# A change to a kernel

A Trainium2 kernel in raw Bass. Each change is traced through the code before it is run; then its result is given, and at the end why.

## The inputs

From the reference program:

~~~python
D_MODEL = 1024
BATCH = 1
SEQ = 256
DEPTH = 1
D_MIX = D_MODEL
D_MLSTM = D_MIX // 2
D_DIFF = D_MIX - D_MLSTM
ML_HEADS = 4
ML_HD = D_MLSTM // ML_HEADS
CONV_W = 4
CHUNK = 128
DA_HEADS = 4
DA_VD = D_DIFF // DA_HEADS
DA_QD = DA_VD // 2
Q_BLOCK = 128
REL_BUCKETS = 32
REL_MAX_DIST = 128
N_GROUPS = 4
EXP_PER_GROUP = 8
N_EXPERTS = N_GROUPS * EXP_PER_GROUP
TOP_K_FINE = 2
D_FF_EXP = 512
EPS = 1e-6
SUBLN_EPS = 1e-5
IN_COLS = 3 * D_MLSTM + 3 * D_DIFF
DEPTH_2 = 2
PLE_DIM = 256
D_FF = 2816
ROPE_THETA = 10000.0
RET_THETA = 10000.0
N_NORMS = 7
A_HEADS = 4
A_DK = 128
A_DV = 128
A_CHUNK = 64
B_Q_HEADS = 8
B_KV_HEADS = 2
B_HEAD_DIM = 64
B_WINDOW = 128
B_BLOCK = 128
C_HEADS = 4
C_DK = 256
C_DV = 512
C_CHUNK = 128
N_EVEN = (DEPTH_2 + 1) // 2
N_ODD = DEPTH_2 // 2
A_KW = A_HEADS * A_DK
A_VW = A_HEADS * A_DV
B_QW = B_Q_HEADS * B_HEAD_DIM
B_KW = B_KV_HEADS * B_HEAD_DIM
EVEN_IN = 2 * A_KW + 2 * A_VW + B_QW + 2 * B_KW
EVEN_OUT = A_VW + B_QW
C_KW = C_HEADS * C_DK
def setup_inputs(seed=0):
    out = dict(first_inputs(seed))
    for name, value in second_inputs(seed + 1).items():
        if name != "x":
            out[name + "_2"] = value
    return out
def setup_inputs(seed=0):
    import zlib
    import numpy as np
    out = dict(_drawn_inputs(seed))
    spreads = {}
    factors = {'b_rg': 3.401,
     'b_re': 3.521,
     'hgrn_lb_2': 6.872,
     'conv_b': 5.058,
     'm_norm_g': 3.312,
     'm_skip': 12.664,
     'da_norm_g': 2.976,
     'norm2_g': 2.815}
    for name, (base, spread) in spreads.items():
        noise = np.random.default_rng([zlib.crc32(name.encode()), seed]).standard_normal(out[name].shape)
        drawn = base * np.exp(spread * noise) if base else spread * noise
        out[name] = __import__('jax').numpy.asarray(drawn.astype(out[name].dtype))
    for name, factor in factors.items():
        out[name] = (out[name] * factor).astype(out[name].dtype)
    return out
~~~

## The kernel

This version passes the check below. Parts that the changes do not touch are left out, as marked.

~~~python
from contextlib import ExitStack
import numpy as np
import concourse.bass as bass
from concourse import mybir
ALU = mybir.AluOpType
ACT = mybir.ActivationFunctionType
F32 = mybir.dt.float32
F32R = mybir.dt.float32r
I32 = mybir.dt.int32
AX = mybir.AxisListType.X
P = 128
T = 256
NT = T // P
D = 1024
KC = D // P
# ... lines 16 to 39 left out
    return np.concatenate(parts, axis=1)
# ... lines 41 to 81 left out
def two_block_kernel(nc, a, out):
# ... lines 83 to 86 left out
    with ctx:
# ... lines 88 to 90 left out
        def sig(name):
            if name not in signals:
                signals[name] = ctx.enter_context(nc.semaphore(name))
            return signals[name]
# ... lines 95 to 104 left out
        scr = sb("scr", [P, 2048])
# ... lines 106 to 110 left out
        sm = sb("sm", [P, 176])
        nrounds_i = sb("nrounds_i", [1, 8], I32)
        acc = ctx.enter_context(nc.psum_tensor("acc", [P, 4, 512], F32))
# ... lines 114 to 116 left out
        def cst(name):
            c0, n = COLS[name]
            if name in ALWAYS_NAMES:
                return cA[:, c0:c0 + n]
            return cB[:, c0:c0 + n]
        ident = cst("ident")
        rd = ah[:, :, :].bitcast(F32)
        pF = arena[:, 0:5120]
        F_C, F_V, F_Z, F_Q, F_K = 0, 1024, 2048, 3072, 4096
# ... lines 126 to 179 left out
        rope = ((arena[:, 7168:7424], arena[:, 7680:7936], arena[:, 7168:7424], arena[:, 7424:7680]),
# ... lines 181 to 183 left out
        junk = arena[:, 4096:6144].rearrange("p (t d) -> p t d", t=NT)
        diag = arena[:, 6144:6400].rearrange("p (t n) -> p t n", t=NT)
        sg = arena[:, 0:2048].rearrange("p (t d) -> p t d", t=NT)
# ... lines 187 to 200 left out
        UB, n = {}, 0
# ... lines 202 to 217 left out
            def more(self, name, n=1):
                self.seen[name] = self.seen.get(name, 0) + n
                self.eng.wait_ge(sig(name), self.seen[name])
            def passed(self, name, n=1):
                self.seen[name] = self.seen.get(name, 0) + n
        def turned_at(c, t0=0, t1=T):
            bank = (pw[:, 0, :], pw[:, 1, :], pw[:, 2, :], pw[:, 2, :], pw[:, 3, :], pw[:, 3, :], acc[:, 1, :], acc[:, 1, :])[c]
# ... lines 225 to 230 left out
        def plain_turned(t, c):
            bank = (acc[:, c // 4, :], pw[:, c // 4, :])[t]
# ... lines 233 to 236 left out
        def _(sp):
            w = Waits(sp)
            def load(ep, u, src, it=0, shape="p k n -> p (k n)"):
# ... lines 240 to 244 left out
                dst = raw[:, slot, :].rearrange("p (k n) -> p k n", k=k)
# ... lines 246 to 253 left out
            def expert_unit(n, x, dst_slot=None, landed="m_landed"):
# ... lines 255 to 263 left out
                dst = space.rearrange("p (k n) -> p k n", k=src.shape[1])
# ... lines 265 to 341 left out
            for t in range(NT):
                for half in range(2):
                    sp.wait_ge(sig("out_ready"), 2 * t + half + 1)
                    part = slice(half * 512, (half + 1) * 512)
# ... lines 346 to 348 left out
        def _(pool):
# ... lines 350 to 416 left out
        def _(pe):
# ... lines 418 to 554 left out
            def diff_out(h):
# ... lines 556 to 562 left out
                v0, v1 = vd[:, 0, h * P:(h + 1) * P], vd[:, 1, h * P:(h + 1) * P]
# ... lines 564 to 790 left out
            pe.sem_inc(sig("b_used"), RING)
            def turn_normed(idle=(0, 14)):
                for t in range(NT):
                    keep_clock(idle[t], acc[:, 0, :] if t else pw[:, 3, :])
                    w.more("diag_ready")
                    for c in range(KC):
                        last = mm(turned_at(c, t * P, (t + 1) * P), x[:, t, c * P:(c + 1) * P], diag[:, t, :])
                        if t == NT - 1 and (c < 2 or c % 2):
                            last.then_inc(sig("turned"), 1)
            def turn_tile(t, spare):
                w.more("diag_ready")
                for c in range(KC):
                    last = mm(tile_turned(t, c, spare), x[:, t, c * P:(c + 1) * P], diag[:, t, :])
                    if c in (0, 1, 4, 7):
                        last.then_inc(sig("turned"), 1)
            def pair_tile(ep, u, t, bank, slots):
# ... lines 807 to 812 stand in the diff
                return last
            def ffn(l, n, idx):
                u0 = UB[(l, f"ffn{n}")]
                if idx == 0:
                    turn_normed((29, 0))
                    pairs_of("b", u0, 0, arriving=True).then_inc(sig("b_used"), 1)
# ... lines 819 to 827 stand in the diff
                    by_tile = idx > 0 and b == 0
                    if not by_tile:
                        pe.wait_ge(sig("ff_gate"), it * 2 + n)
                    pairs_of("b", u, 0, it=it, per=6).then_inc(sig("b_used"), 1)
                    if by_tile:
                        w.more("dve_for_pe", 2)
                        for c in range(2):
                            for t in range(NT):
                                turned = pe.transpose(acc[:, 0, c * T + t * P:c * T + (t + 1) * P], hid_rows[:, t, c * P:(c + 1) * P], ident)
                        turned.then_inc(sig("psum_for_act"), 1)
                    else:
                        pe.wait_ge(sig("ff_up"), it * 2 + n)
                    pairs_of("b", u + 1, 2, it=it, per=6).then_inc(sig("b_used"), 1)
# ... lines 841 to 853 left out
                if n == 2:
                    w.more("p_loaded", 16)
                    pe.wait_ge(sig("ff_gate"), activations(idx, FB - 1))
                    for c in range(2):
                        for t in range(NT):
                            last = pe.transpose(pw[:, 0, c * T + t * P:c * T + (t + 1) * P], pt[:, t, c * P:(c + 1) * P], ident)
                    last.then_inc(sig("psum_for_act"), 1)
# ... lines 861 to 871 stand in the diff
                    return last
                def turn_plain(t):
                    for c in range(KC):
                        last = pe.transpose(plain_turned(t, c), x[:, t, c * P:(c + 1) * P], ident)
                        if c % 4 == 3:
                            last.then_inc(sig("turned"), 1)
                w.more("act_ready")
                weighted(v0, 12, 0, pw[:, 0:2, :], True, True).then_inc(sig("psum_for_act"), 1)
                w.more("dve_for_pe")
                turn_plain(0)
                weighted(v0, 12, 1, pw[:, 2:4, :], True, True).then_inc(sig("b_used"), 1)
                w.more("dve_for_pe")
                w.more("pp_ready")
                turn_plain(1)
                w.more("act_ready", KC)
# ... lines 887 to 895 stand in the diff
                seen = [0]
                def evacuated(n):
                    if n > seen[0]:
                        w.more("proj_evac", n - seen[0])
                        seen[0] = n
                def rotated():
                    evacuated(3)
                    for c in range(4):
                        mm(acc[:, c // 2, (c % 2) * T:(c % 2 + 1) * T], cst("rot"), qb[:, c * T:(c + 1) * T])
                    for g in range(2):
                        mm(acc[:, 2, g * T:(g + 1) * T], cst(f"dup{g}"), kb)
# ... lines 907 to 934 left out
                for p in range(11):
# ... lines 936 to 945 left out
                    last.then_inc(sig("b_used"), 1)
# ... lines 947 to 974 left out
                for h in range(NH):
# ... lines 976 to 981 left out
                    v0, v1 = ia[:, 0, h * P:(h + 1) * P], ia[:, 1, h * P:(h + 1) * P]
# ... lines 983 to 986 left out
                w.more("act_ready", 2)
                o0 = UB[(0, "mix_out")]
# ... lines 989 to 992 left out
                w.more("act_ready", 4)
                last_rows("b", ((o0 + 2, 0), (o0 + 3, 2)), lambda i: None)
            def odd():
                u0 = UB[(1, "mix_in")]
# ... lines 997 to 1003 stand in the diff
                    if h >= 2:
                        w.more("pairs_used")
                    b = acc[:, h % 2, :]
                    for part, (s0, c0, n) in enumerate(((0, 0, T), (P, T, P))):
# ... lines 1008 to 1012 left out
                def attended(h):
# ... lines 1014 to 1018 left out
                    v0, v1 = vo[:, 0, h * 512:(h + 1) * 512], vo[:, 1, h * 512:(h + 1) * 512]
# ... lines 1020 to 1032 left out
                def go_unit(p, bank):
                    features("b", u0 + p, bank).then_inc(sig("b_used"), 1)
                for p in range(2, 10):
# ... lines 1036 to 1039 left out
                    pairs_of("b", u0 + p, 2 - 2 * (p % 2)).then_inc(sig("b_used"), 1)
# ... lines 1041 to 1043 left out
                for v in range(1, 4):
                    if v >= 2:
                        w.more("proj_evac")
                    token_pair("b", u0 + 9 + 2 * v, 2 - 2 * (v % 2)).then_inc(sig("b_used"), 2)
# ... lines 1048 to 1090 left out
        def _(act):
            w = Waits(act)
            def split(ep, u, it=0, per=0):
                act.wait_ge(sig(f"{ep}_landed{u % RING}"), 16 * ((per // RING) * it + (u // RING + 1)))
                act.activation(wh[:, u % RING, :], raw[:, u % RING, :], ACT.Copy).then_inc(sig(f"{ep}_hi"), 1)
            def used(ep, u, it=0, per=0):
                act.wait_ge(sig(f"{ep}_used"), per * it + (u + 1 + RING))
# ... lines 1098 to 1102 left out
            def silu_table():
                act.activation(sm[:, 170:171], cst("tie")[:, 0:1], ACT.Silu)
# ... lines 1105 to 1109 left out
            act.activation(junk1[:, 1, :], x[:, 1, :], ACT.Square, accum_out=sm[:, 11:12]).then_inc(sig("act_step"), 1)
# ... lines 1111 to 1128 left out
            def num_copy(h):
                w.more("heads_ready")
                bank = (acc[:, 2, :], acc[:, 3, :], pw[:, 2, :], pw[:, 3, :])[h]
# ... lines 1132 to 1136 left out
            def diff_exps(h):
                w.more("exponents_ready", 2)
                lo = dlog[h % 2]
                for c in range(2):
                    k = 96 + 4 * (h % 2) + c
                    act.activation(lo[:, c, 0:P], lo[:, c, 0:P], ACT.Exp, bias=sm[:, k:k + 1],
                                   accum_out=sm[:, k + 8:k + 9]).then_inc(sig("exponentials"), 1)
                    act.activation(lo[:, c, P:P + T], lo[:, c, P:P + T], ACT.Exp, bias=sm[:, k + 2:k + 3],
                                   accum_out=sm[:, k + 10:k + 11]).then_inc(sig("exponentials"), 1)
# ... lines 1146 to 1200 left out
            for g in range(2 * NH):
                act.activation(square_out[:, g, :], ob[:, g // NH, g % NH, :], ACT.Square, bias=sm[:, 40 + g:41 + g],
                               accum_out=sm[:, 64 + g:65 + g]).then_inc(sig("squares"), 1)
# ... lines 1204 to 1234 left out
            def square_x(t, to=junk):
                for half in range(2):
                    w.more("x_new")
                    part = slice(half * 512, (half + 1) * 512)
                    act.activation(to[:, t, part], x[:, t, part], ACT.Square,
                                   accum_out=sm[:, 152 + 2 * t + half:153 + 2 * t + half]).then_inc(sig("squares"), 1)
# ... lines 1241 to 1284 left out
            def ahead(u, n):
                for j in range(n):
                    split("b", u + j)
            def high_tile(t, chunks, col, spare):
                for c in chunks:
                    if c in (0, 1, 2, 5):
                        w.more("turned")
                    act.activation(ah[:, c, tok(t)], tile_turned(t, c, spare), ACT.Copy, scale=col(c)).then_inc(sig("high"), 1)
# ... lines 1293 to 1297 left out
            def ffn(l, n, idx):
                u0 = UB[(l, f"ffn{n}")]
                if idx == 0:
                    highs(lambda c: norm_col(0, 0, c))
                def activate(par, it, b):
                    act.wait_ge(sig("ff_gate"), it * 2 + activations(idx, b))
                    g = scr[:, par * 512:(par + 1) * 512]
                    act.activation(g, g, ACT.Silu).then_inc(sig("ff_silu"), 1)
# ... lines 1306 to 1312 stand in the diff
                    split("b", u + 1, it, 6)
                    activate(b % 2, it, b)
                    split("b", u + 2, it, 6)
# ... lines 1316 to 1322 stand in the diff
                            w.more("psum_for_act")
                        else:
                            used("b", u0 + 1)
                        act.activation(gate_tok[:, t, :], pw[:, 2 + t, 0:256], ACT.Silu).then_inc(sig("act_for_dve"), 1)
                    split("b", u0 + 4)
                    w.more("psum_for_act")
# ... lines 1329 to 1343 left out
            def residual_rms(u, factor, normed=True, col=None, spare=0):
                sqrt_table()
                for t in range(NT):
                    between = col is not None and t == 1
                    if t == 0:
                        w.more("first_tile")
                    else:
                        used("b", u)
                    for half in range(2):
                        if half == 1:
                            w.more("gained")
                        act.activation(junk[:, t, half * 512:(half + 1) * 512], acc[:, 2 * t + half, :], ACT.Square,
                                       accum_out=sm[:, 152 + 2 * t + half:153 + 2 * t + half]).then_inc(sig("squares"), 1)
                        if between:
                            high_tile(0, (half,), col, spare)
                    sum_root(t, factor)
# ... lines 1360 to 1404 stand in the diff
                act.activation(sin, trig_in[l], ACT.Sin).then_inc(sig("act_result"), 1)
                act.activation(cos, trig_in[l], ACT.Sin, scale=0.5).then_inc(sig("act_result"), 1)
            def ple(l):
                w.passed("x_new", 4)
                v0 = UB[(l, "ple_proj")]
                w.more("psum_for_act")
                act.activation(pp[:, 0, :].rearrange("p (b n) -> p b n", b=2), pw[:, 0:2, :], ACT.Copy).then_inc(sig("pp_ready"), 1)
                plain_high_tile(0)
                used("b", v0)
# ... lines 1414 to 1420 left out
            def even():
# ... lines 1422 to 1442 left out
                def exponentials(s):
                    for h in (2 * s, 2 * s + 1):
                        k = 96 + 8 * (h % 2)
                        w.more("exponents_ready")
                        for t, (c0, n) in enumerate(((0, P), (P, T))):
                            e = swl[h % 2][:, c0:c0 + n]
                            act.activation(e, e, ACT.Exp, bias=sm[:, k + t:k + t + 1], accum_out=sm[:, k + 2 + t:k + 3 + t]).then_inc(sig("exponentials"), 1)
# ... lines 1450 to 1493 left out
                w.more("dve_result")
                act.activation(sm[:, 72:80], sm[:, 64:72], ACT.Sqrt).then_inc(sig("act_result"), 1)
# ... lines 1496 to 1506 stand in the diff
                    act.activation(arena[:, c0:c0 + 512], pw[:, bank, :], ACT.Silu).then_inc(sig("proj_evac"), 1)
                def evac_v(v):
                    used("b", u0 + (10 + 2 * v if v else 1))
                    bank = (2 - 2 * (v % 2)) if v else 0
                    act.activation(vo[:, :, v * 512:(v + 1) * 512], pw[:, bank:bank + 2, :], ACT.Copy).then_inc(sig("v_copied"), 1)
                    w.more("v_copied")
                    act.sem_inc(sig("proj_evac"), 1)
                def head_copies(h):
                    w.more("heads_ready")
                    for t in range(NT):
# ... lines 1517 to 1519 left out
                        act.activation(acc[:, 2 + t, :], acc[:, 2 + t, :], ACT.Square, accum_out=sm[:, 136 + g:137 + g]).then_inc(sig("ro_copied"), 1)
# ... lines 1521 to 1524 left out
                        c = (2 * b + 8) % 16
                        act.activation(ah[:, c:c + 2, :], two(go[:, b * 512:(b + 1) * 512]), ACT.Copy).then_inc(sig("out_high"), 1)
# ... lines 1527 to 1534 stand in the diff
                        evac_v((j - 14) // 2)
                    if j in (18, 20):
# ... lines 1537 to 1551 left out
                split("b", o0 + 2)
                out_high(2)
                split("b", o0 + 3)
# ... lines 1555 to 1561 stand in the diff
                (even, odd)[l]()
                ffn(l, 2, 2 * l + 1)
                ple(l)
        @block.vector
        def _(dve):
# ... lines 1567 to 1570 left out
            def split(ep, u, it=0, per=0):
                dve.wait_ge(sig(f"{ep}_hi"), per * it + (u + 1))
                dve.tensor_tensor(wl[:, u % RING, :], raw[:, u % RING, :], wh[:, u % RING, :].bitcast(F32),
                                  ALU.subtract).then_inc(sig(f"{ep}_lo"), 1)
            def lows(col):
                for c in range(KC):
# ... lines 1577 to 1580 left out
                    dve.scalar_tensor_tensor(al[:, c, :], turned_at(c), col(c), rd[:, c, :], ALU.mult,
                                             ALU.subtract).then_inc(sig("act_ready"), 1)
            def low_tile(t, chunks, col, spare):
                for c in chunks:
                    if c in (0, 1, 2, 5):
                        w.more("high", 1 if c < 2 else 3)
                    dve.scalar_tensor_tensor(al[:, c, tok(t)], tile_turned(t, c, spare), col(c), rd[:, c, tok(t)], ALU.mult,
                                             ALU.subtract).then_inc(sig("act_ready"), 1)
            def plain_low_tile(t):
                for c in range(KC):
                    if c % 4 == 0:
                        w.more("high", 4)
                    dve.tensor_tensor(al[:, c, tok(t)], plain_turned(t, c), rd[:, c, tok(t)],
                                      ALU.subtract).then_inc(sig("act_ready"), 1)
# ... lines 1595 to 1613 left out
            def convolution():
                w.more("proj_evac", 2)
                w.more("vcol")
                for s in range(4):
                    for c in range(4):
                        src, dst = pF[:, F_C + c * T:F_C + (c + 1) * T], cact[:, c * T:(c + 1) * T]
# ... lines 1620 to 1626 left out
                dve.sem_inc(sig("dve_result"), 1)
            def lam():
# ... lines 1629 to 1631 left out
                dve.sem_inc(sig("lam"), 1)
            def gate_rows():
# ... lines 1634 to 1650 left out
                dve.sem_inc(sig("gate_rows"), 1)
# ... lines 1652 to 1670 left out
            for h in range(NH):
# ... lines 1672 to 1675 left out
                dve.sem_inc(sig("exponents_ready"), 1)
            def diff_max(h):
# ... lines 1678 to 1685 left out
                dve.sem_inc(sig("pairs_used"), 1)
                for t, (c0, n) in enumerate(((0, P), (P, T))):
                    dve.tensor_reduce(sm[:, k + 2 * t:k + 2 * t + 2], lo[:, :, c0:c0 + n], AX, ALU.max, negate=True).then_inc(sig("exponents_ready"), 1)
            def diff_weights(h):
# ... lines 1690 to 1703 left out
                dve.sem_inc(sig("weights_ready"), 1)
# ... lines 1705 to 1710 left out
            for h in range(NH):
                w.more("pairs_ready")
                bank = (acc[:, 2, :], acc[:, 3, :], pw[:, 2, :], pw[:, 3, :])[h]
                then(dve.scalar_tensor_tensor(mw[h], bank[:, 0:384], P ** -0.5, mw[h], ALU.mult, ALU.mult))
                dve.sem_inc(sig("weights_ready"), 1)
# ... lines 1716 to 1799 left out
            def halves(t):
                return [(h, x[:, t, h * 512:(h + 1) * 512]) for h in range(2)]
            def sum_halves(t):
                w.more("squares", 2)
                dve.tensor_tensor(sm[:, 10 + t:11 + t], sm[:, 152 + 2 * t:153 + 2 * t], sm[:, 153 + 2 * t:154 + 2 * t],
                                  ALU.add).then_inc(sig("sum_ready"), 1)
            def rstd(t):
                w.more("rms_ready")
                then(dve.reciprocal(sm[:, 14 + t:15 + t], sm[:, 12 + t:13 + t]))
            w.more("gain_loaded", 16)
            for t in range(NT):
# ... lines 1811 to 1814 left out
                for h, xh in halves(t):
                    dve.tensor_tensor(xh, xh, acc[:, 2 * t + h, :], ALU.add).then_inc(sig("x_new"), 1)
# ... lines 1817 to 1825 left out
            dve.sem_inc(sig("gain_free"), 1)
# ... lines 1827 to 1847 left out
            dve.sem_inc(sig("dve_result"), 1)
# ... lines 1849 to 1861 left out
            dve.sem_inc(sig("dve_result"), 1)
# ... lines 1863 to 1871 left out
            dve.sem_inc(sig("masks"), 1)
# ... lines 1873 to 1883 left out
            dve.sem_inc(sig("positions_read"), 1)
# ... lines 1885 to 1900 left out
            dve.sem_inc(sig("rounds_ready"), 1)
# ... lines 1902 to 1927 left out
            def diagonal(t):
                sum_halves(t)
                rstd(t)
                dve.tensor_scalar(diag[:, t, :], ident, sm[:, 14 + t:15 + t], None, ALU.mult).then_inc(sig("diag_ready"), 1)
            for t in range(NT):
                dve.wait_ge(sig("scattered"), t + 1)
                for h, xh in halves(t):
                    dve.tensor_tensor(xh, xh, acc[:, 2 * t + h, :], ALU.add).then_inc(sig("x_new"), 1)
            w.more("x_new", 4)
            w.more("gain_loaded", 16)
            for t in range(NT):
                sum_halves(t)
                rstd(t)
                for h, xh in halves(t):
                    dve.scalar_tensor_tensor(xh, xh, sm[:, 14 + t:15 + t], gb[:, h * 512:(h + 1) * 512], ALU.mult, ALU.mult).then_inc(sig("x_new"), 1)
            w.more("x_new", 4)
            dve.sem_inc(sig("gain_free"), 1)
# ... lines 1945 to 1948 left out
            def ahead(u, n):
                for j in range(n):
                    split("b", u + j)
            def normed_half(t, h):
                dve.scalar_tensor_tensor(x[:, t, h * 512:(h + 1) * 512], scr[:, t * D + h * 512:t * D + (h + 1) * 512],
                                         sm[:, 14 + t:15 + t], x[:, t, h * 512:(h + 1) * 512],
                                         ALU.mult, ALU.add).then_inc(sig("x_new"), 1)
            def add_normed(u, normed=True, col=None, spare=0):
                w.more("gain_loaded", 16)
                for t in range(NT):
                    between = col is not None and t == 1
                    if t == 0:
                        w.more("first_tile")
                    else:
                        dve.wait_ge(sig("b_used"), u + 1 + RING)
# ... lines 1964 to 1966 left out
                    if between:
                        low_tile(0, (0,), col, spare)
                    w.more("gained")
                    w.more("dve_step")
                    if t == 1:
                        dve.sem_inc(sig("gain_free"), 1)
                    w.more("squares")
                    dve.tensor_tensor(sm[:, 10 + t:11 + t], sm[:, 152 + 2 * t:153 + 2 * t], sm[:, 153 + 2 * t:154 + 2 * t],
                                      ALU.add).then_inc(sig("sum_ready"), 1)
# ... lines 1976 to 1990 stand in the diff
                        dve.sem_inc(sig("dve_for_pe"), 1)
                if col is not None:
                    low_tile(1, range(KC), col, spare)
            def add_gated(normed, col=None):
# ... lines 1995 to 2016 stand in the diff
                        normed_half(t, h)
# ... lines 2018 to 2032 stand in the diff
                u0 = UB[(l, f"ffn{n}")]
                if idx == 0:
                    lows(lambda c: norm_col(0, 0, c))
                    split("b", u0 + 1)
                def activate(par, it, b):
                    hb = scr[:, 1024 + par * 512:1536 + par * 512]
                    g = scr[:, par * 512:(par + 1) * 512]
                    n = activations(idx, b)
                    dve.wait_ge(sig("b_used"), it * 6 + (u0 + (3 * b if b else 1) + RING))
                    dve.reduce_sum(two(g), pw[:, 0:2, :].rearrange("p m (h t) -> p m t h", h=2), AX).then_inc(sig("ff_gate"), 1)
                    dve.wait_ge(sig("b_used"), it * 6 + (u0 + (3 * b + 1 if b else 2) + RING))
# ... lines 2044 to 2076 left out
                if n == 2:
                    w.more("high")
                    dve.tensor_tensor(al[:, 12:14, :], two(pw[:, 0, :]),
                                      rd[:, 12:14, :], ALU.subtract).then_inc(sig("act_ready"), 1)
                add_normed(u0 + 32, n == 1, (lambda c: norm_col(1, 2, c)) if idx == 2 else None, 2)
            def ple(l):
                v0 = UB[(l, "ple_proj")]
                plain_low_tile(0)
                split("b", v0 + 2)
                split("b", v0 + 3)
                plain_low_tile(1)
                split("b", v0 + 4)
                if l == 0:
# ... lines 2090 to 2097 stand in the diff
                then(dve.tensor_scalar(ang, ang, freq, None, ALU.mult))
                magic = 12582912.0
                then(dve.tensor_scalar(k, ang, 1.0 / TWO_PI, magic, ALU.mult, ALU.add))
                then(dve.tensor_scalar(k, k, magic, None, ALU.subtract))
                c1 = 6.28125
                c2 = float(np.round((TWO_PI - c1) * 2 ** 20) / 2 ** 20)
                for c in (c1, c2, TWO_PI - c1 - c2):
# ... lines 2105 to 2110 stand in the diff
            def even():
                u0 = UB[(0, "mix_in")]
# ... lines 2113 to 2119 stand in the diff
                b16 = bsum.rearrange("p (g c) -> p g c", c=64)
                kd16 = kd.rearrange("p (g c) -> p g c", c=64)
                def log_sums():
                    w.more("act_result")
                    dve.tensor_scalar(fk, fk, -1.0, 1.0, ALU.mult, ALU.add).then_inc(sig("dve_step"), 1)
                    for g in range(16):
                        dve.tensor_tensor_scan(bsum[:, g * 64:(g + 1) * 64], cst("mask3")[:, P:P + 64], kd[:, g * 64:(g + 1) * 64],
                                               0.0, ALU.mult, ALU.add).then_inc(sig("dve_step"), 1)
                    w.more("dve_step", 17)
                    dve.sem_inc(sig("dve_result"), 1)
                def remaining_logs():
                    dve.tensor_tensor(kd16, b16[:, :, 63:64].broadcast_to([P, 16, 64]), b16, ALU.subtract).then_inc(sig("dve_result"), 1)
                def decayed():
# ... lines 2133 to 2146 left out
                    dve.sem_inc(sig("hgrn_ready"), 1)
                _, _, cos, sin = rope[0]
# ... lines 2149 to 2152 left out
                def roped():
# ... lines 2154 to 2156 left out
                    dve.tensor_tensor(v4(tmp, 4), q_psum, over(sin, 4), ALU.mult).then_inc(sig("dve_step"), 1)
                    dve.tensor_tensor(v4(qr, 4), v4(qb, 4), over(cos, 4), ALU.mult).then_inc(sig("dve_step"), 1)
                    dve.tensor_tensor(v4(kr, 2), v4(acc[:, 2, :], 2), over(cos, 2), ALU.mult).then_inc(sig("dve_step"), 1)
                    dve.tensor_tensor(v4(scr[:, 1024:1536], 2), v4(acc[:, 3, :], 2), over(sin, 2), ALU.mult).then_inc(sig("dve_step"), 1)
# ... lines 2161 to 2164 left out
                    dve.sem_inc(sig("roped"), 1)
                def forget():
# ... lines 2167 to 2171 left out
                    dve.sem_inc(sig("dve_result"), 1)
                def soft(s):
                    for h in (2 * s, 2 * s + 1):
# ... lines 2175 to 2180 left out
                        dve.sem_inc(sig("pairs_used"), 1)
# ... lines 2182 to 2185 left out
                def weighed(s):
                    for h in (2 * s, 2 * s + 1):
# ... lines 2188 to 2195 left out
                        dve.sem_inc(sig("weights_ready"), 1)
# ... lines 2197 to 2218 left out
                def masked(h):
# ... lines 2220 to 2223 left out
                    dve.sem_inc(sig("pairs_used"), 1)
                    dve.sem_inc(sig("weights_ready"), 1)
# ... lines 2226 to 2229 left out
                for b in range(2):
                    dve.tensor_tensor(al[:, 8 + 2 * b:10 + 2 * b, :], two(acc[:, 2 + b, :]),
                                      rd[:, 8 + 2 * b:10 + 2 * b, :], ALU.subtract).then_inc(sig("act_ready"), 1)
# ... lines 2233 to 2244 left out
                for h in range(NH):
                    w.more("high")
                    dve.tensor_tensor(al[:, h, :], ga[:, h * T:(h + 1) * T], rd[:, h, :], ALU.subtract).then_inc(sig("act_ready"), 1)
                ahead(UB[(0, "ffn2")], 2)
                add_normed(UB[(0, "mix_out")] + 3, col=lambda c: norm_col(0, 4, c))
# ... lines 2250 to 2257 stand in the diff
                    t1, t2 = scr[:, 512:768], scr[:, 768:1024]
                    dve.tensor_tensor(t1, x2, sin, ALU.mult).then_inc(sig("dve_step"), 1)
                    dve.tensor_tensor(t2, x1, sin, ALU.mult).then_inc(sig("dve_step"), 1)
                    w.more("dve_step", 2)
                    dve.tensor_tensor(x1, x1, cos, ALU.mult).then_inc(sig("dve_step"), 1)
                    dve.tensor_tensor(x2, x2, cos, ALU.mult).then_inc(sig("dve_step"), 1)
# ... lines 2264 to 2267 left out
                def decayed(h):
# ... lines 2269 to 2276 left out
                    dve.sem_inc(sig("pairs_used"), 1)
                    dve.sem_inc(sig("weights_ready"), 1)
# ... lines 2279 to 2288 left out
                def evac_qk(p):
                    dve.wait_ge(sig("b_used"), u0 + p + 1 + RING)
                    c, b = (p - 2) * 512, 2 - 2 * (p % 2)
                    then(dve.reduce_sum(two(arena[:, c:c + 512]), pw[:, b:b + 2, :].rearrange("p m (h t) -> p m t h", h=2), AX))
                    dve.sem_inc(sig("qk_evac"), 1)
                o0 = UB[(1, "mix_out")]
                for j in range(3, 24):
# ... lines 2296 to 2301 stand in the diff
                            dve.sem_inc(sig("roped"), 1)
                    if j in (16, 18, 20, 22):
                        decayed((j - 16) // 2)
# ... lines 2305 to 2341 left out
~~~

## The check

Each version is built for the chip and then run in the instruction-level simulator with its race detector on. The run must end, and the outputs must be finite and agree with the reference within bounds. A version can fail by a data race, a semaphore race, a deadlock, NaN or inf, wrong values, a read of memory that it has not written, or a refusal by the build. The simulator fills memory that was never written with NaN and refuses most reads of bytes that still belong to an earlier tile.

## Change 1, to the kernel above

~~~diff
--- before.py
+++ after.py
@@ -807,6 +807,8 @@
                 unit_ready(ep, u + 1)
                 out = pw[:, bank + t, :].rearrange("p (a n) -> p a n", a=2)
                 for k in range(KC):
+                    if t == 0 and k == KC - 1:
+                        turn_tile(1, 2 - bank)
                     w.more("act_ready")
                     last = mm3(out, ah[:, k, tok(t)], al[:, k, tok(t)], wh[:, slots, k * 256:(k + 1) * 256],
                                wl[:, slots, k * 256:(k + 1) * 256], k == 0, k == KC - 1)
@@ -819,9 +821,9 @@
                     pairs_of("b", u0 + 1, 2).then_inc(sig("b_used"), 1)
                 else:
                     slots = slice(u0 % RING, u0 % RING + 2)
-                    turn_tile(0, 0)
+                    if idx != 2:
+                        turn_tile(0, 0)
                     pair_tile("b", u0, 0, 2, slots).then_inc(sig("psum_for_act"), 1)
-                    turn_tile(1, 0)
                     pair_tile("b", u0, 1, 2, slots).then_inc(sig("b_used"), 2)
                 def step(it, b, last=False):
                     u, n = u0 + 2 + 3 * b, activations(idx, b)
@@ -861,11 +863,11 @@
                 last_rows("b", ((u0 + 31, 10), (u0 + 32, 8)), lambda i: pe.wait_ge(sig("ff_ready"), activations(idx, FB - 2 + i)))
             def ple(l):
                 v0 = UB[(l, "ple_proj")]
-                def weighted(u, chunk, t, dst, start, stop):
+                def weighted(u, chunk, t, dst, start, stop, halves=(0, 1)):
                     unit_ready("b", u)
                     s = u % RING
                     for kk in range(2):
-                        for half in range(2):
+                        for half in halves:
                             c = kk * D + half * 512
                             last = mm3(dst[:, half, :], ah[:, chunk + kk, tok(t)], al[:, chunk + kk, tok(t)], wh[:, s, c:c + 512],
                                        wl[:, s, c:c + 512], start and kk == 0, stop and kk == 1)
@@ -887,9 +889,15 @@
                 for j in range(4):
                     last = weighted(v0 + 1 + j, 2 * j, 0, acc[:, 0:2, :], j == 0, j == 3)
                 last.then_inc(sig("first_tile"), 1)
-                for j in range(4):
-                    w.more("act_ready", 2)
-                    weighted(v0 + 1 + j, 2 * j, 1, acc[:, 2:4, :], j == 0, j == 3).then_inc(sig("b_used"), 1)
+                w.more("act_ready", KC)
+                for half in range(2):
+                    for j in range(4):
+                        last = weighted(v0 + 1 + j, 2 * j, 1, acc[:, 2:4, :], j == 0, j == 3, (half,))
+                    if half == 0:
+                        last.then_inc(sig("psum_for_act"), 1)
+                        if l == 0:
+                            turn_tile(0, 0)
+                last.then_inc(sig("b_used"), 4)
             def even():
                 u0 = UB[(0, "mix_in")]
                 turn_normed()
@@ -997,7 +1005,6 @@
                 slots = slice(0, RING, RING - 1)
                 turn_tile(0, 2)
                 pair_tile("b", u0, 0, 0, slots)
-                turn_tile(1, 2)
                 pair_tile("b", u0, 1, 0, slots).then_inc(sig("b_used"), 2)
                 def pairs(h):
                     w.more("roped")
@@ -1306,7 +1313,8 @@
                     act.wait_ge(sig("ff_hid"), it * 2 + activations(idx, b))
                     act.activation(ah[:, 8 + 2 * par:10 + 2 * par, :],
                                    two(scr[:, 1024 + par * 512:1536 + par * 512]), ACT.Copy).then_inc(sig("ff_high"), 1)
-                silu_table()
+                if idx == 0:
+                    silu_table()
                 def step(it, b):
                     u = u0 + 2 + 3 * b
                     split("b", u, it, 6)
@@ -1316,7 +1324,8 @@
                 if idx == 0:
                     step(0, 0)
                 else:
-                    split("b", u0 + 2)
+                    if idx == 2:
+                        split("b", u0 + 2)
                     split("b", u0 + 3)
                     for t in range(NT):
                         if t == 0:
@@ -1360,45 +1369,49 @@
                     if between:
                         high_tile(0, (2, 3, 4), col, spare)
                     if normed:
-                        squares_of_x(t)
-                        if between:
-                            high_tile(0, (5, 6, 7), col, spare)
+                        for half in range(2):
+                            square_of_x(t, half)
+                            if between and half == 0:
+                                high_tile(0, (5, 6, 7), col, spare)
                         sum_root(t)
                 if col is not None:
+                    if spare == 0:
+                        silu_table()
                     high_tile(1, range(KC), col, spare)
-            def squares_of_x(t):
-                for half in range(2):
-                    w.more("x_new")
-                    part = slice(half * 512, (half + 1) * 512)
-                    act.activation(junk[:, t, part], x[:, t, part], ACT.Square,
-                                   accum_out=sm[:, 152 + 2 * t + half:153 + 2 * t + half]).then_inc(sig("squares"), 1)
+            def square_of_x(t, half):
+                w.more("x_new")
+                part = slice(half * 512, (half + 1) * 512)
+                act.activation(junk[:, t, part], x[:, t, part], ACT.Square,
+                               accum_out=sm[:, 152 + 2 * t + half:153 + 2 * t + half]).then_inc(sig("squares"), 1)
             def gated_rms(u, col=None):
                 for t in range(NT):
-                    between = col is not None and t == 1
                     act.activation(sm[:, 158:159], cst("tie")[:, 0:1], ACT.Sigmoid)
                     if t == 0:
                         w.more("first_tile")
-                    else:
-                        used("b", u)
                     for half in range(2):
+                        if t == 1 and half == 0:
+                            w.more("psum_for_act")
+                        if t == 1 and half == 1:
+                            if col is not None:
+                                high_tile(0, range(KC), col, 0)
+                            used("b", u)
                         act.activation(sg[:, t, half * 512:(half + 1) * 512], acc[:, 2 * t + half, :], ACT.Sigmoid).then_inc(sig("act_for_dve"), 1)
-                    if between:
-                        high_tile(0, (0, 1), col, 0)
+                        if half == 0:
+                            square_of_y(t, half)
                     sqrt_table()
-                    for half in range(2):
-                        w.more("ple_y")
-                        act.activation(junk[:, t, half * 512:(half + 1) * 512], sg[:, t, half * 512:(half + 1) * 512], ACT.Square,
-                                       accum_out=sm[:, 152 + 2 * t + half:153 + 2 * t + half]).then_inc(sig("squares"), 1)
+                    square_of_y(t, 1)
                     sum_root(t)
-                    if between:
-                        high_tile(0, (2, 3, 4), col, 0)
                     if col is not None:
-                        squares_of_x(t)
-                        if between:
-                            high_tile(0, (5, 6, 7), col, 0)
+                        for half in range(2):
+                            square_of_x(t, half)
                         sum_root(t)
                 if col is not None:
+                    silu_table()
                     high_tile(1, range(KC), col, 0)
+            def square_of_y(t, half):
+                w.more("ple_y")
+                act.activation(junk[:, t, half * 512:(half + 1) * 512], sg[:, t, half * 512:(half + 1) * 512], ACT.Square,
+                               accum_out=sm[:, 152 + 2 * t + half:153 + 2 * t + half]).then_inc(sig("squares"), 1)
             def trig(l):
                 w.more("dve_result")
                 _, _, cos, sin = rope[l]
@@ -1496,11 +1509,10 @@
                 for h in range(NH):
                     w.more("head_gated")
                     act.activation(ah[:, h, :], ga[:, h * T:(h + 1) * T], ACT.Copy).then_inc(sig("high"), 1)
-                ahead(UB[(0, "ffn2")], 2)
+                ahead(UB[(0, "ffn2")], 3)
                 residual_rms(UB[(0, "mix_out")] + 3, 1.0, col=lambda c: norm_col(0, 4, c))
             def odd():
                 u0 = UB[(1, "mix_in")]
-                trig(1)
                 def evac_go(p, bank):
                     used("b", u0 + p)
                     c0 = 8192 + (ODD_ORDER[p] - 16) * 512
@@ -1527,8 +1539,10 @@
                 o0 = UB[(1, "mix_out")]
                 for j in range(3, 24):
                     split("b", u0 + j)
-                    if j == 5:
+                    if j == 4:
                         evac_v(0)
+                    if j == 7:
+                        trig(1)
                     if j == 13:
                         evac_go(10, 2)
                     if j in (16, 18, 20):
@@ -1555,7 +1569,7 @@
                 out_high(3)
                 for j in range(4, 8):
                     split("b", o0 + j)
-                ahead(UB[(1, "ffn2")], 2)
+                ahead(UB[(1, "ffn2")], 3)
                 residual_rms(o0 + 7, 1.0, col=lambda c: norm_col(1, 4, c))
             for l in range(2):
                 ffn(l, 1, 2 * l)
@@ -1976,15 +1990,17 @@
                     if between:
                         low_tile(0, (1,), col, spare)
                     rstd(t)
-                    for h in range(2):
-                        normed_half(t, h)
+                    normed_half(t, 0)
                     if between:
                         low_tile(0, (2, 3, 4), col, spare)
+                    normed_half(t, 1)
+                    if between:
+                        low_tile(0, (5, 6, 7), col, spare)
                     w.more("x_new", 2)
+                    if col is not None and spare == 2 and t == 0:
+                        dve.sem_inc(sig("pos_space"), 1)
                     if normed:
                         sum_halves(t)
-                        if between:
-                            low_tile(0, (5, 6, 7), col, spare)
                         rstd(t)
                         dve.tensor_scalar(diag[:, t, :], ident, sm[:, 14 + t:15 + t], None, ALU.mult).then_inc(sig("diag_ready"), 1)
                     else:
@@ -1995,22 +2011,17 @@
                 w.passed("first_tile")
                 w.more("gain_loaded", 16)
                 for t in range(NT):
-                    between = col is not None and t == 1
                     for h in range(2):
+                        if t == 1 and h == 1 and col is not None:
+                            low_tile(0, range(KC), col, 0)
                         part = slice(h * 512, (h + 1) * 512)
                         w.more("act_for_dve")
                         dve.tensor_tensor(sg[:, t, part], sg[:, t, part], pp[:, t, part], ALU.mult).then_inc(sig("ple_y"), 1)
-                    if between:
-                        low_tile(0, (0,), col, 0)
-                    w.more("ple_y", 2)
-                    for h in range(2):
-                        part = slice(h * 512, (h + 1) * 512)
+                        w.more("ple_y")
                         dve.tensor_tensor(scr[:, t * D + h * 512:t * D + (h + 1) * 512], sg[:, t, part], gb[:, part], ALU.mult).then_inc(sig("dve_step"), 1)
                     w.more("dve_step", 2)
                     if t == 1:
                         dve.sem_inc(sig("gain_free"), 1)
-                    if between:
-                        low_tile(0, (1,), col, 0)
                     sum_halves(t)
                     rstd(t)
                     for h in range(2):
@@ -2018,15 +2029,9 @@
                         if not normed:
                             w.more("x_new")
                             dve.sem_inc(sig("out_ready"), 1)
-                    if between:
-                        low_tile(0, (2, 3, 4), col, 0)
                     if normed:
                         w.more("x_new", 2)
-                        sum_halves(t)
-                        if between:
-                            low_tile(0, (5, 6, 7), col, 0)
-                        rstd(t)
-                        dve.tensor_scalar(diag[:, t, :], ident, sm[:, 14 + t:15 + t], None, ALU.mult).then_inc(sig("diag_ready"), 1)
+                        diagonal(t)
                 if col is not None:
                     low_tile(1, range(KC), col, 0)
             def ffn(l, n, idx):
@@ -2090,8 +2095,8 @@
                     ahead(v0 + 5, 2)
                 w.more("pp_late")
                 add_gated(l == 0, (lambda c: norm_col(1, 0, c)) if l == 0 else None)
-            def trig(l, freq):
-                pos, k, cos, sin = rope[l]
+            def trig_angles(l, freq):
+                pos, k, _, _ = rope[l]
                 ang = trig_in[l]
                 w.more("pos", 32)
                 then(dve.tensor_copy(ang, pos.bitcast(I32)))
@@ -2105,6 +2110,8 @@
                     then(dve.scalar_tensor_tensor(ang, k, -c, ang, ALU.mult, ALU.add))
                 then(dve.tensor_scalar(ang, ang, 3.1415925, -3.1415925, ALU.min, ALU.max))
                 dve.sem_inc(sig("dve_result"), 1)
+            def trig_cosines(l):
+                _, _, cos, _ = rope[l]
                 w.more("act_result", 2)
                 then(dve.tensor_tensor(cos, cos, cos, ALU.mult))
                 then(dve.tensor_scalar(cos, cos, -2.0, 1.0, ALU.mult, ALU.add))
@@ -2113,7 +2120,8 @@
                 split("b", u0 + 2)
                 lows(lambda c: norm_col(0, 2, c))
                 dve.sem_inc(sig("pos_space"), 1)
-                trig(0, cst("freq_b"))
+                trig_angles(0, cst("freq_b"))
+                trig_cosines(0)
                 dve.tensor_tensor(sm[:, 120:124], vcol[:, P + V_LB:P + V_LB + 4], vcol[:, P + V_LB + 4:P + V_LB + 8], ALU.subtract).then_inc(sig("dve_result"), 1)
                 w.more("act_result")
                 then(dve.tensor_scalar(sm[:, 128:132], sm[:, 124:128], -1.0, 1.0, ALU.mult, ALU.add))
@@ -2250,8 +2258,6 @@
             def odd():
                 u0 = UB[(1, "mix_in")]
                 split("b", u0 + 2)
-                dve.sem_inc(sig("pos_space"), 1)
-                trig(1, cst("freq_c"))
                 _, _, cos, sin = rope[1]
                 def turn(c):
                     x1, x2 = (arena[:, (2 * c + k) * T:(2 * c + k + 1) * T] for k in range(2))
@@ -2296,6 +2302,10 @@
                     if 5 <= j < 13:
                         evac_qk(j - 3)
                     split("b", u0 + j)
+                    if j == 6:
+                        trig_angles(1, cst("freq_c"))
+                    if j == 8:
+                        trig_cosines(1)
                     if 11 <= j < 19:
                         turn((j - 11) // 2 + 4 * ((j - 11) % 2))
                         if j % 2 == 0:
~~~

### Trace

1. Hunks in order.
 - `pair_tile`: `turn_tile(1, 2 - bank)` is issued inside tile 0, before its k = 7 wait.
 - PE `ffn`: idx 2 no longer issues `turn_tile(0, 0)`, and the later `turn_tile(1, 0)` goes.
 - PE `ple`: `weighted` gains `halves`. Tile 1 runs by half, with a new `psum_for_act` increment, `turn_tile(0, 0)` when l = 0, and one `b_used` += 4.
 - PE `odd`: `turn_tile(1, 2)` goes.
 - ACT `ffn`: `silu_table()` and `split("b", u0 + 2)` become conditional.
 - ACT `residual_rms` and `gated_rms`: squares go by half, and tile 0's high parts move.
 - ACT `even`/`odd`: `ahead` 2 becomes 3; `evac_v(0)` moves to j = 4 and `trig(1)` to j = 7.
 - DVE `add_normed`, `add_gated`: the matching reorder, plus `pos_space` at tile 0 when spare is 2.
 - DVE `trig` splits into angles (j = 6) and cosines (j = 8).

2. `pair_tile`. The ffn bank is 2, so spare is 0; the odd bank is 0, so spare is 2. Both equal the removed calls. Can PE overwrite tile 0's turned chunk 7 while it is still read? PE has waited for only seven `act_ready`, then takes `diag_ready` for tile 1. In `add_normed` at t = 1, DVE issues `low_tile(0, (5, 6, 7))`, then `sum_halves(1)`, `rstd(1)` and the diag write that increments `diag_ready`. The low parts wait on `high`, so the ACT reads precede them. The Trainium skill states that the VectorE queue is strict FIFO and that engine-attached updates fire on completion. Diag's increment therefore follows chunk 7's read. The order is less direct than the old eighth `act_ready`, but it exists.

3. Does that wait form a cycle? DVE's tile-1 diag needs ACT squares and `rms_ready`. ACT reaches them without `psum_for_act` from the pair, which it takes only in `ffn`, after `high_tile(1, ...)`. No cycle. The accumulation continues in `pw[bank + 0]`, while the turned tiles' pw banks are chosen by spare, away from pw[bank..bank+1]. The inner function's `last` is local, so `pair_tile`'s own `last` is the k = 7 product.

4. `add_normed` against `residual_rms` at t = 1. DVE: `normed_half(1,0)`, low 2-4, `normed_half(1,1)`, low 5-7, wait `x_new` 2, `sum_halves`. ACT: high 2-4, square of half 0 (needs the first `x_new`), high 5-7, square of half 1 (needs the second), `sum_root`. DVE's second half needs high 2-4, already issued; low 5-7 needs high 5-7, which precede the second square. `sum_ready` comes last. Counts stay at 1+1+3+3 `high` waits and 2 squares.

5. PE `ple`, tile 1. The old waits were 4 × 2 `act_ready`; the new one is KC = 8. Each half accumulates over j = 0..3 in its own bank, acc[2] then acc[3], with start at j = 0, kk = 0. After half 0 comes `psum_for_act` += 1, matched by ACT's `if t == 1 and half == 0: w.more("psum_for_act")` for both layers. ACT then reads acc[2] while PE writes the turned tile and acc[3]. Tile 0's turned banks already avoided acc[2:4], since `residual_rms` interleaved those reads with live tile-1 data, and avoided pw[2:4], the pair's outputs. The remaining banks, acc[0:2] and pw[0:2], are free. Tile 0's sigmoids precede its `diag_ready`, and the plain reads of pw[0:2] precede the eight `act_ready`.

6. Can delaying `b_used` starve the ring? PE's `turn_tile(0, 0)` waits for DVE's `diagonal(0)`, which follows `ahead(v0 + 5, 2)`. Hence units v0+5 and v0+6 must land without units v0+1..v0+4 being released. RING's definition is left out. With `per // RING` and per = 6 it must divide 6, and units v0+1..v0+4 are resident together, so it is 6. Units v0+5 and v0+6 reuse the slots of v0-1 and v0, and v0 is released by `weighted(v0, 12, 1, ...)`. Unit v0+7 would need v0+1, and idx 2 keeps its split after `gated_rms`. The suspected deadlock closes, and the total of four increments is unchanged.

7. `add_gated` against `gated_rms`, t = 1. ACT: sigmoid half 0, square of y half 0 (`ple_y`), `high_tile(0, all)`, `used`, sigmoid half 1. DVE: multiply half 0, gain, `low_tile(0, all)`, `act_for_dve` for half 1. PE's `turn_tile(0, 0)` waits for tile 0's diag, which DVE made in trip t = 0. No circle. The high and low writes go to `tok(0)` columns, whereas PE's half 1 reads `tok(1)`; tile 0's products finished before `first_tile`. The `dve_step` count of the gain products remains 2 per tile.

8. `ahead` of 3. Even: ffn2 follows mix_out's four units, so its third unit reuses o0's slot, used before the last pair o0+2, o0+3. Odd: the third unit reuses o0+4; the final `last_rows` there is left out, so its release is not visible, though `residual_rms(o0 + 7)` and the other two printed calls suggest that it holds only the last two units. Splits stay in unit order: idx 1 and 3 skip u0+2 in `ffn`, idx 2 keeps it. `silu_table` is called where spare is 0 and in the l = 0 `gated_rms`, before idx 1, 3 and 2.

9. `pos_space`. Only idx 2's `add_normed` passes spare 2 with a column function, so one increment replaces the one removed from `odd`. It fires at t = 0 after `w.more("x_new", 2)`, when both reads of scr[0:1024] have completed. rope[1]'s addresses are left out. If the positions were in that part of scr, tile 1's use of scr[1024:2048] would not touch them, and `turn`'s temporaries 512:1024 begin only at j = 11. No printed line shows an overlap.

10. Trig placement. DVE at j = 6 waits `pos` 32 and increments `dve_result`; ACT takes it at j = 7 after split u0+7; DVE's j = 7 split needs only that split; at j = 8 it waits `act_result` 2. The first `turn` is at j = 11, after the cosines. `evac_v(0)` at j = 4 needs only units u0 and u0+1 and frees pw[0:2] sooner.

11. No fault is established. The riskiest access is PE's overwrite of turned banks before the eighth `act_ready`, closed by the `diag_ready` increment after `low_tile(0, (5, 6, 7))`. The unseen rope[1] addresses and odd `last_rows` leave some doubt. A pass is forecast.

Verdict before the run: it passes the check (chance of passing: 77 in 100).

### Result

The version passed the check. It also gave the right result on a Trainium2 chip.

## Why change 1 passed

A near version failed with a data race:

~~~text
RaceCondition: Single-core race (core 0)
WRITE(scr) without proper synchronization with prior op WRITE(scr) that updates pos to 48, but this WRITE only waited on pos >= 32. The prior op is SDMA packets on SWDGE queue 0 (qPoolDynamic) engines 0,1,2,3,4,5,6,7,8,9,10,11,12,13,14,15 (#35 on engine 0).
Prior Instruction I-830 :  PL DMACopy wait:S[pos_space]>=2 out=[dt.int32@scr_set+512:[[2048, 128], [1, 256]]] in=[dt.int32@in_positions_2_set:[[0, 128], [1, 256]]] queue=qPoolDynamic mode=Copy oob_is_err=True cce_op=AluOpType.bypass single_packet=False ant_dge_precooked=False  update:S[pos]+=16
[cut]
~~~

From that version to this one:

~~~diff
--- before.py
+++ after.py
@@ -1998,5 +1998,5 @@
                         low_tile(0, (5, 6, 7), col, spare)
                     w.more("x_new", 2)
-                    if spare == 2 and t == 0:
+                    if col is not None and spare == 2 and t == 0:
                         dve.sem_inc(sig("pos_space"), 1)
                     if normed:
~~~

The easy place to break is the early `pos_space` increment, which lets Pool's DMA write layer 1's positions into `scr`. The message prints that DMA, I-830: it waits `S[pos_space]>=2` and writes 256 int32 per row at `scr_set+512`.

In the passing version there are two printed increments. One is in `even`. The other is in `add_normed` under `if col is not None and spare == 2 and t == 0:`, placed after `w.more("x_new", 2)`. Both reads of `scr[:, 0:1024]` by `normed_half(0, h)` have then completed, and tile 1 reads `scr[:, 1024:2048]`. Positions are converted at j = 6; `turn`, which writes `scr[:, 512:1024]`, starts at j = 11.

Every `ffn` passes spare 2, and only idx 2 passes a column function. Without `col is not None`, idx 0 gives the first increment and `even` the second, so I-830 is released in layer 0. It takes `pos` to 48, but the flagged write to `scr` waited only for 32. That write is not named. Likely it is a layer-1 write to that range, such as the gate space `g` at `par * 512` with par 1. The deciding rule comes from code and message: the count that frees a buffer must be reached only after its last earlier user.

The trace in hindsight. Step 9 decided it: "Only idx 2's `add_normed` passes spare 2 with a column function, so one increment replaces the one removed from `odd`." That is the exact condition the near version lacks. Step 1's summary, "`pos_space` at tile 0 when spare is 2", leaves out `col is not None`; read literally it describes the near version, and step 9 gives the full condition. Step 9 left rope[1]'s addresses open; the message places the DMA's target at `scr` offset 512, inside the half whose reads are awaited. Step 6 inferred RING = 6, and step 8 rested on the left-out odd `last_rows`; step 5 inferred the turned banks. The pass found no fault there, but it prints none of those values. The separate chip run gave the right result."}

To carry over. When a buffer-release increment moves into a helper shared by several callers, count which calls satisfy its condition and which count the waiting DMA needs, then check that the buffer's earlier users have finished at that count.
